# A change to a kernel

A Trainium2 kernel in Tile. Each change is traced through the code before it is run; then its result is given, and at the end why.

## The inputs

From the reference program:

~~~python
D_MODEL = 2048
BATCH = 1
SEQ = 256
DEPTH = 2
GRID_W = 64
HEAD_DIM = 128
MIX_WIDTH = D_MODEL
EPS = 1e-6
A_WIDTH = MIX_WIDTH // 2
A_GROUPS = 8
A_GROUP_DIM = A_WIDTH // A_GROUPS
CHUNK = 128
B_WIDTH = MIX_WIDTH - A_WIDTH
HYENA_ORDER = 2
HYENA_EMB = 33
HYENA_BANDS = (HYENA_EMB - 1) // 2
HYENA_FFN = 64
HYENA_TARGET = 1e-2
HYENA_FAST = 0.3
HYENA_SLOW = 1.5
AB_IN = 2 * A_WIDTH + (HYENA_ORDER + 1) * B_WIDTH
C_WIDTH = MIX_WIDTH // 2
C_HEADS = C_WIDTH // HEAD_DIM
NA_KH = 8
NA_KW = 16
D_WIDTH = MIX_WIDTH - C_WIDTH
D_HEADS = 8
D_HALF = D_WIDTH // (2 * D_HEADS)
Q_BLOCK = 128
ROPE_THETA = 10000.0
CD_IN = 3 * C_WIDTH + 3 * D_WIDTH
D_FF = 256 * ((8 * D_MODEL // 3 + 255) // 256)
N_EVEN = (DEPTH + 1) // 2
N_ODD = DEPTH // 2
kernel_name = 'hybrid_gmlp_hyena_natten_diffattn_encoder'
_first_inputs = setup_inputs
~~~

The reference program's inputs, by name, type and shape:

~~~text
x: float32 [1, 256, 2048]
norm_mix: float32 [2, 2048]
norm_ffn: float32 [2, 2048]
w_out: float32 [2, 2048, 2048]
ffn_up: float32 [2, 2048, 11264]
ffn_conv_w: float32 [2, 3, 11264]
ffn_conv_b: float32 [2, 11264]
ffn_down: float32 [2, 5632, 2048]
final_norm: float32 [2048]
ab_w_in: float32 [1, 2048, 5120]
a_vnorm: float32 [1, 1024]
a_ws: float32 [1, 8, 128, 128]
a_bs: float32 [1, 8, 128]
b_conv_w: float32 [1, 3, 3072]
b_conv_b: float32 [1, 3072]
b_filt_w1: float32 [1, 33, 64]
b_filt_b1: float32 [1, 64]
b_filt_w2: float32 [1, 64, 64]
b_filt_b2: float32 [1, 64]
b_filt_w3: float32 [1, 64, 4096]
b_filt_freq: float32 [1, 2, 64]
b_skip: float32 [1, 2, 1024]
cd_w_in: float32 [1, 2048, 6144]
c_rpb: float32 [1, 8, 15, 31]
d_lambda: float32 [1, 4, 64]
d_subln: float32 [1, 128]
~~~

## The kernel

This version passes the check below.

~~~python
import math
from collections import deque
from contextlib import ExitStack
import numpy as np
import concourse.bass as bass
import concourse.tile as tile
from concourse import mybir
from concourse.masks import make_identity
from concourse._compat import with_exitstack
F32 = mybir.dt.float32
BF16 = mybir.dt.bfloat16
F32R = mybir.dt.float32r
AF = mybir.ActivationFunctionType
ALU = mybir.AluOpType
AX = mybir.AxisListType
PSUM = bass.MemoryType.PSUM
P = 128
T = 256
NT = 2
D = 2048
NB = 512
KT = D // P
FF = 5632
EPS = 1e-6
AW = 1024
HALF = 512
MAGIC = 12582912.0
TWO_PI = 2.0 * math.pi
C1 = 6.28125
C2 = float(np.float32(TWO_PI - C1) - np.float32(0))
C2 = float((np.float32(C2).view(np.int32) & np.int32(-4096)).view(np.float32))
C3 = TWO_PI - C1 - C2
PI_LIM = 3.1415925
LAM_INIT = 0.8 - 0.6 * math.exp(-0.3 * 1)
FFN_HALVES = [(0, 6), (6, 11)]
OUT_PARTS = [(0, 12), (12, 4)]
N_RAW = 4
N_SPLIT = 4
CK = 2
LEAD_DMA = 6
LEAD_SPLIT = 2
LC_WAIT = 3
def bc(ap, pos, n):
    u = ap.unsqueeze(pos)
    shape = list(u.shape)
    shape[pos] = n
    return u.to_broadcast(shape)
@with_exitstack
def trunk(ctx: ExitStack, tc: tile.TileContext, A, out, dbg=None):
    nc = tc.nc
    ACT, DVE, PE, POOL = nc.scalar, nc.vector, nc.tensor, nc.gpsimd
    cp = ctx.enter_context(tc.tile_pool(name="cp", bufs=1))
    wp = ctx.enter_context(tc.tile_pool(name="wp", bufs=1))
    ep = ctx.enter_context(tc.tile_pool(name="ep", bufs=1))
    ps = ctx.enter_context(tc.tile_pool(name="ps", bufs=1, space=PSUM))
    uid = [0]
    def nm(s):
        uid[0] += 1
        return f"{s}{uid[0]}"
    def acc_tile():
        return ps.tile([P, NB], F32, tag="acc", name=nm("acc"), bufs=4)
    def tp_tile():
        return ps.tile([P, NB], F32, tag="tp", name=nm("tp"), bufs=4)
    def dump(key, ap):
        if dbg is not None and key in dbg:
            nc.gpsimd.dma_start(dbg[key], ap)
    chunks = []
    def plan(w, k0, nk, c0):
        for k in range(k0, k0 + nk, CK):
            chunks.append((w, k, c0))
    def plan_block(w, c0):
        plan(w, 0, KT, c0)
    w_in = [A["ab_w_in"], A["cd_w_in"]]
    IN0 = [AW, AW + NB, 0, NB]
    for h in range(2):
        IN0 += [2048 + s * 1024 + h * HALF for s in range(3)]
    IN1 = []
    for base in (0, 3072):
        for g in range(2):
            IN1 += [base + s * 1024 + g * NB for s in (2, 0, 1)]
    for layer, cols in enumerate((IN0, IN1)):
        for c0 in cols:
            plan_block(w_in[layer], c0)
        for k0, nk in OUT_PARTS:
            for n in range(4):
                plan(A["w_out"][layer], k0, nk, n * NB)
        for b0, b1 in FFN_HALVES:
            for b in range(b0, b1):
                plan_block(A["ffn_up"][layer], b * NB)
                plan_block(A["ffn_up"][layer], FF + b * NB)
            for n in range(4):
                plan(A["ffn_down"][layer], 4 * b0, 4 * (b1 - b0), n * NB)
    raws, splits = {}, {}
    st = {"dma": 0, "split": 0, "use": 0}
    def issue_dma(i):
        w, k, c0 = chunks[i]
        r = wp.tile([P, CK, NB], F32, tag="raw", name=nm("raw"), bufs=N_RAW)
        nc.sync.dma_start(
            r, w[k * P:(k + CK) * P, c0:c0 + NB].rearrange("(k p) c -> p k c", p=P))
        raws[i] = r
    def issue_split(i):
        r = raws.pop(i)
        wh = wp.tile([P, CK, NB], F32R, tag="wh", name=nm("wh"), bufs=N_SPLIT)
        wl = wp.tile([P, CK, NB], F32R, tag="wl", name=nm("wl"), bufs=N_SPLIT)
        ACT.copy(wh, r)
        DVE.tensor_tensor(wl, r, wh.bitcast(F32), ALU.subtract)
        splits[i] = (wh, wl)
    def feed(i):
        with tc.high_priority():
            while st["dma"] < min(len(chunks), i + LEAD_DMA):
                issue_dma(st["dma"])
                st["dma"] += 1
            while st["split"] < min(len(chunks), i + LEAD_SPLIT):
                issue_split(st["split"])
                st["split"] += 1
    soon, later = deque(), deque()
    BLOCKED = object()
    def step(q):
        for task in list(q):
            try:
                if next(task) is not BLOCKED:
                    return
            except StopIteration:
                q.remove(task)
                return
    def between():
        if soon:
            for _ in range(len(soon)):
                step(soon)
        elif later:
            step(later)
    def settle(upto=None):
        while soon:
            step(soon)
        while later and (upto is None or upto in later):
            step(later)
    def gemm(xs, w, k0, c0):
        accs = [acc_tile() for _ in range(NT)]
        n = len(xs)
        for j in range(0, n, CK):
            i = st["use"]
            st["use"] += 1
            feed(i)
            assert chunks[i][1:] == (k0 + j, c0), (chunks[i], k0, j, c0)
            wh, wl = splits.pop(i)
            for q in range(CK):
                xh, xl = xs[j + q]()
                for t in range(NT):
                    ts_ = slice(t * P, (t + 1) * P)
                    first, last = j + q == 0, j + q == n - 1
                    PE.matmul(accs[t], lhsT=xh[:, ts_], rhs=wh[:, q], start=first, stop=False)
                    PE.matmul(accs[t], lhsT=xh[:, ts_], rhs=wl[:, q], start=False, stop=False)
                    mm = PE.matmul(accs[t], lhsT=xl[:, ts_], rhs=wh[:, q], start=False, stop=last)
            with tc.issue_after(mm.ins):
                if j + CK < n:
                    between()
                elif later:
                    step(later)
        return accs
    class Parts:
        def __init__(self, h, l):
            self.h, self.l, self.done = h, l, set()
        def tile(self, k):
            def get():
                assert k in self.done, k
                return self.h[:, k], self.l[:, k]
            return get
        def tiles(self, n):
            return [self.tile(k) for k in range(n)]
        def wrote(self, k, n=1):
            self.done.update(range(k, k + n))
    def mm3(o, ah, al, bh, bl, start, stop):
        PE.matmul(o, lhsT=ah, rhs=bh, start=start, stop=False)
        PE.matmul(o, lhsT=ah, rhs=bl, start=False, stop=False)
        PE.matmul(o, lhsT=al, rhs=bh, start=False, stop=stop)
    def split_to(hi, lo, src):
        ACT.copy(hi, src)
        DVE.tensor_tensor(lo, src, hi.bitcast(F32), ALU.subtract)
    x_sb = cp.tile([P, NT, D], F32, tag="x", name="x_sb")
    def load_x(n):
        nc.sync.dma_start(
            x_sb[:, :, n * NB:(n + 1) * NB],
            A["x"][:, n * NB:(n + 1) * NB].rearrange("(t p) c -> p t c", p=P))
    gains = cp.tile([P, 4, KT], F32, tag="gains", name="gains")
    with tc.high_priority():
        nc.sync.dma_start(gains, A["gains"])
        for n in range(4):
            load_x(n)
            if n < 2:
                for _ in range(2):
                    issue_dma(st["dma"])
                    st["dma"] += 1
    ident = cp.tile([P, P], F32, tag="ident", name="ident")
    make_identity(nc, ident)
    nhalf = cp.tile([P, 16], F32, tag="nhalf", name="nhalf")
    POOL.memset(nhalf, -0.5)
    ones = cp.tile([P, 1], F32, tag="ones", name="ones")
    POOL.memset(ones, 1.0)
    hth = cp.tile([P, KT, T], F32R, tag="hth", name="hth")
    htl = cp.tile([P, KT, T], F32R, tag="htl", name="htl")
    def rsqrt_to(dst, ssq, n, width):
        m = ep.tile([P, width], F32, tag="rsq", name=nm("rsq"), bufs=2)
        DVE.tensor_scalar(m, ssq, 1.0 / n, EPS, op0=ALU.mult, op1=ALU.add)
        POOL.tensor_tensor(dst, m, nhalf[:, :width], ALU.pow)
    def e_tile():
        return ep.tile([P, NB], F32, tag="e", name=nm("e"), bufs=3)
    def junk_tile():
        return ep.tile([P, NB], BF16, tag="junk", name=nm("junk"), bufs=1)
    class Norm:
        def __init__(self, gi):
            self.gi = gi
            self.ss = ep.tile([P, NT, 4], F32, tag="ss", name=nm("ss"), bufs=2)
            self.h = Parts(hth, htl)
        def squares(self, n):
            for t in range(NT):
                ACT.activation(junk_tile(), x_sb[:, t, n * NB:(n + 1) * NB], AF.Square,
                               accum_out=self.ss[:, t, n:n + 1])
        def turn(self, n):
            for j in range(2):
                tp = tp_tile().rearrange("p (k t) -> p k t", k=2)
                for q in range(2):
                    kt = 4 * n + 2 * j + q
                    for t in range(NT):
                        PE.transpose(tp[:, q, t * P:(t + 1) * P],
                                     x_sb[:, t, kt * P:(kt + 1) * P], ident)
                for q in range(2):
                    kt = 4 * n + 2 * j + q
                    g = gains[:, self.gi, kt:kt + 1]
                    self.last = ACT.activation(hth[:, kt], tp[:, q], AF.Copy, scale=g)
                    DVE.scalar_tensor_tensor(htl[:, kt], tp[:, q], g, hth[:, kt].bitcast(F32),
                                             op0=ALU.mult, op1=ALU.subtract)
                    self.h.wrote(kt)
        def turn_soon(self, n):
            def run():
                self.turn(n)
                yield
            soon.append(run())
        def finish(self):
            s = ep.tile([P, NT], F32, tag="ssum", name=nm("ssum"), bufs=2)
            DVE.tensor_reduce(s, self.ss, AX.X, ALU.add)
            self.rs = ep.tile([P, NT], F32, tag="rs", name=nm("rs"), bufs=2)
            rsqrt_to(self.rs, s, D, NT)
    def add_residual(accs, n):
        for t in range(NT):
            xs = x_sb[:, t, n * NB:(n + 1) * NB]
            DVE.tensor_tensor(xs, accs[t], xs, ALU.add)
    def evac(accs, rs):
        es = []
        for t in range(NT):
            e = e_tile()
            ACT.activation(e, accs[t], AF.Copy, scale=rs[:, t:t + 1])
            es.append(e)
        return es
    def transposed(es):
        tps = []
        for j in range(2):
            tp = tp_tile().rearrange("p (k t) -> p k t", k=2)
            for q in range(2):
                f = 2 * j + q
                for t in range(NT):
                    PE.transpose(tp[:, q, t * P:(t + 1) * P], es[t][:, f * P:(f + 1) * P], ident)
            tps.append(tp)
        return tps
    def dwconv(es, cw, base, dst):
        tps = transposed(es)
        for f in range(4):
            tp = tps[f // 2][:, f % 2]
            w = cw[:, base + f]
            d = dst[:, f]
            ACT.activation(d, tp, AF.Identity, bias=w[:, 3:4], scale=w[:, 1:2])
            DVE.scalar_tensor_tensor(d[:, 1:T], tp[:, 0:T - 1], w[:, 0:1], d[:, 1:T],
                                     op0=ALU.mult, op1=ALU.add)
            DVE.scalar_tensor_tensor(d[:, 0:T - 1], tp[:, 1:T], w[:, 2:3], d[:, 0:T - 1],
                                     op0=ALU.mult, op1=ALU.add)
    def out_proj(layer, mix, waits, norm):
        for part, (k0, nk) in enumerate(OUT_PARTS):
            settle(waits[part])
            xs = [mix[k // 4].tile(k % 4) for k in range(k0, k0 + nk)]
            for n in range(4):
                accs = gemm(xs, A["w_out"][layer], k0, n * NB)
                add_residual(accs, n)
                if part == 1:
                    norm.squares(n)
                    norm.turn_soon(n)
    def ffn(layer, pre, norm, each):
        with tc.tile_pool(name=f"ffn{layer}", bufs=1) as fp:
            g = Parts(fp.tile([P, 24, T], F32R, tag="gth", name=nm("gth")),
                      fp.tile([P, 24, T], F32R, tag="gtl", name=nm("gtl")))
            cw = fp.tile([P, 2 * FF // P, 4], F32, tag="cw", name=nm("cw"))
            nc.gpsimd.dma_start(cw, A["ffn_conv"][layer])
            pair = []
            def glu(es, s, c0, k):
                d = fp.tile([P, 4, T], F32, tag=f"cv{s}", name=nm("cv"), bufs=2)
                dwconv(es, cw, c0 // P, d)
                pair.append(d)
                if s == 0:
                    ACT.activation(d, d, AF.Silu)
                else:
                    gt, vt = pair
                    pair.clear()
                    DVE.tensor_tensor(gt, gt, vt, ALU.mult)
                    split_to(g.h[:, k:k + 4], g.l[:, k:k + 4], gt)
                    g.wrote(k, 4)
                yield
            for part, (b0, b1) in enumerate(FFN_HALVES):
                g.done.clear()
                for b in range(b0, b1):
                    for s in range(2):
                        c0 = s * FF + b * NB
                        accs = gemm(pre.h.tiles(KT), A["ffn_up"][layer], 0, c0)
                        if part == 0 and b == 0 and s == 0:
                            pre.finish()
                        soon.append(glu(evac(accs, pre.rs), s, c0, 4 * (b - b0)))
                for n in range(4):
                    accs = gemm(g.tiles(4 * (b1 - b0)), A["ffn_down"][layer], 4 * b0, n * NB)
                    add_residual(accs, n)
                    if part == 1:
                        norm.squares(n)
                        each(n)
            settle()
    def layer0(pre, norm):
        with ExitStack() as es_:
            mp = es_.enter_context(tc.tile_pool(name="mix0", bufs=1))
            def mt(shape, tag, dt=F32, bufs=1):
                return mp.tile(shape, dt, tag=tag, name=nm(tag), bufs=bufs)
            def mix_tile(i):
                return Parts(mt([P, 4, T], f"mh{i}", F32R), mt([P, 4, T], f"ml{i}", F32R))
            mix = [mix_tile(i) for i in range(3)]
            w_in = A["ab_w_in"]
            fsm = mt([P, 4], "fsm")
            nc.scalar.dma_start(fsm, A["filt_small"])
            w1 = mt([33, 64], "w1")
            nc.scalar.dma_start(w1, A["b_filt_w1"])
            w2 = mt([64, P], "w2")
            nc.scalar.dma_start(w2, A["filt_w2"])
            zt = mt([33, T], "ko")
            nc.scalar.dma_start(zt, A["filt_z"])
            fh = mt([P, 4, P], "fh", F32R)
            fl = mt([P, 4, P], "fl", F32R)
            gh = mt([P, 4, T], "gh", F32R)
            gl = mt([P, 4, T], "gl", F32R)
            for tl, key in ((fh, "dft_f_hi"), (fl, "dft_f_lo"), (gh, "dft_g_hi"), (gl, "dft_g_lo")):
                nc.gpsimd.dma_start(tl, A[key])
            hcw = mt([P, 24, 4], "hcw")
            nc.gpsimd.dma_start(hcw, A["hy_conv"])
            skip = mt([P, 2, 8], "skip")
            nc.gpsimd.dma_start(skip, A["hy_skip"])
            avg = mt([P, AW], "w")
            nc.gpsimd.dma_start(avg, A["a_vnorm"].partition_broadcast(P))
            wst = mt([P, 8, P], "tm")
            nc.gpsimd.dma_start(wst, A["a_wst"])
            bst = mt([P, 8], "bst")
            nc.gpsimd.dma_start(bst, A["a_bst"])
            CQ = 256
            hs = mt([P, T], "hs")
            hd = mt([P, T], "hd")
            def filt_mlp():
                h = zt
                for i, w in enumerate((w1, w2)):
                    r = P if i else 64
                    pt = tp_tile()[:r, :T]
                    PE.matmul(pt, lhsT=w, rhs=h, start=True, stop=True)
                    a = mt([r, T], "uv")
                    DVE.tensor_scalar(a, pt, fsm[:r, i:i + 1], fsm[:r, 2 + i:3 + i],
                                      op0=ALU.add, op1=ALU.mult)
                    m = mt([r, T], "zh")
                    DVE.tensor_scalar(m, a, 1.0 / TWO_PI, MAGIC, op0=ALU.mult, op1=ALU.add)
                    DVE.tensor_scalar(m, m, MAGIC, None, op0=ALU.subtract)
                    for c in (C1, C2, C3):
                        DVE.scalar_tensor_tensor(a, m, -c, a, op0=ALU.mult, op1=ALU.add)
                    DVE.tensor_scalar(a, a, PI_LIM, -PI_LIM, op0=ALU.min, op1=ALU.max)
                    h = hs if i else mt([64, T], "zl")
                    ACT.activation(h, a, AF.Sin)
                    yield
                    yield
                DVE.memset(hs[64:, 0:1], 0.0)
                DVE.tensor_scalar(hd[:64], hs[:64], -1.0, None, op0=ALU.mult)
                DVE.tensor_copy(hd[64:], hs[64:])
            def forward(ah, al, per):
                pe, po = (tp_tile().rearrange("p (j c) -> p j c", j=2) for _ in range(2))
                for p, o in ((1, po), (0, pe)):
                    for r in range(2):
                        i = (p, r) if per else (p,)
                        mm3(o[:, r], fh[:, 2 * p + r], fl[:, 2 * p + r],
                            ah[(slice(None),) + i], al[(slice(None),) + i], True, True)
                return pe, po
            def butterfly(pe, po, dst):
                t = mt([P, 2, CQ], "ko")
                ACT.copy(t, po)
                DVE.tensor_tensor(dst[:, 0], pe, t, ALU.add)
                DVE.tensor_tensor(dst[:, 1], pe, t, ALU.subtract)
            def filt_unit(half, order, kq, rn):
                for pc in range(2):
                    c0 = half * HALF + pc * CQ
                    win = mt([P, 2, CQ], "uh")
                    nc.scalar.dma_start(win, A["decay"][:, :, c0:c0 + CQ])
                    w3 = mt([P, CQ], "ul")
                    nc.scalar.dma_start(w3, A["filt_w3"][:, order, c0:c0 + CQ])
                    sd = mt([P, 2, 2, CQ], "uv")
                    sdh = mt([P, 2, 2, CQ], "zh", F32R)
                    sdl = mt([P, 2, 2, CQ], "zl", F32R)
                    ha = mt([P, CQ], "ha")
                    has = []
                    for p in range(2):
                        pt = tp_tile().rearrange("p (j c) -> p j c", j=2)
                        for j, h in enumerate((hs, hd)):
                            PE.matmul(pt[:, j], lhsT=h[:, p * P:(p + 1) * P], rhs=w3,
                                      start=True, stop=True)
                        DVE.tensor_tensor(sd[:, p], pt, bc(win[:, p], 1, 2), ALU.mult)
                        split_to(sdh[:, p], sdl[:, p], sd[:, p])
                        ab = mt([P, 2, CQ], "ko")
                        ACT.activation(ab, sd[:, p], AF.Abs)
                        has.append(ab[:, 0] if p else ha)
                        DVE.tensor_tensor(has[p], ab[:, 0], ab[:, 1], ALU.max)
                    yield
                    yield
                    pn = tp_tile()
                    for q in range(2):
                        for p in range(2):
                            PE.matmul(pn[:, q:q + 1], lhsT=has[p][:, q * P:(q + 1) * P], rhs=ones,
                                      start=p == 0, stop=p == 1)
                    nrm = mt([P, 2], "nrm")
                    DVE.tensor_scalar(nrm, pn[:, :2], 256.0, None, op0=ALU.mult)
                    DVE.reciprocal(rn[:, 2 * pc:2 * pc + 2], nrm)
                    pe, po = forward(sdh, sdl, True)
                    butterfly(pe, po, kq[pc])
                    yield
            def long_conv(half, order, u, kq, rn, dst):
                def back(pc, wh, wl):
                    py = tp_tile().rearrange("p (q s) -> p q s", q=2)
                    for q in range(2):
                        cs = slice(q * P, (q + 1) * P)
                        for i, r in ((0, 0), (1, 0), (0, 1), (1, 1)):
                            mm3(py[:, q], wh[:, i, r, cs], wl[:, i, r, cs],
                                gh[:, 2 * i + r], gl[:, 2 * i + r], i + r == 0, i + r == 2)
                        f = 2 * pc + q
                        ACT.activation(dst[:, f], u[:, f], AF.Copy,
                                       scale=skip[:, order, 4 * half + f:4 * half + f + 1])
                        dv = dst[:, f].rearrange("p (s two) -> p two s", two=2)
                        DVE.scalar_tensor_tensor(dv, py[:, q].rearrange("p (two s) -> p two s", two=2), rn[:, f:f + 1], dv,
                                                 op0=ALU.mult, op1=ALU.add)
                for pc in range(2):
                    uh = mt([P, 2, CQ], "uh", F32R)
                    ul = mt([P, 2, CQ], "ul", F32R)
                    tu = tp_tile().rearrange("p (j c) -> p j c", j=2)
                    for q in range(2):
                        uv_ = u[:, 2 * pc + q].rearrange("p (s two) -> p two s", two=2)
                        for p in range(2):
                            PE.transpose(tu[:, p, q * P:(q + 1) * P], uv_[:, p], ident)
                    split_to(uh, ul, tu)
                    yield
                    pe, po = forward(uh, ul, False)
                    uv = mt([P, 2, 2, CQ], "uv")
                    butterfly(pe, po, uv)
                    k = kq[pc]
                    w = mt([P, 2, 2, CQ], "w")
                    tm = mt([P, 2, 2, CQ], "tm")
                    DVE.tensor_tensor(tm, k, uv, ALU.mult)
                    DVE.tensor_tensor(w[:, :, 0], tm[:, :, 0], tm[:, :, 1], ALU.add)
                    DVE.tensor_tensor(tm[:, :, 0], k[:, :, 0], uv[:, :, 1], ALU.mult)
                    DVE.tensor_tensor(tm[:, :, 1], k[:, :, 1], uv[:, :, 0], ALU.mult)
                    DVE.tensor_tensor(w[:, :, 1], tm[:, :, 0], tm[:, :, 1], ALU.subtract)
                    wh = mt([P, 2, 2, CQ], "zh", F32R)
                    wl = mt([P, 2, 2, CQ], "zl", F32R)
                    split_to(wh, wl, w)
                    for _ in range(LC_WAIT):
                        yield
                    back(pc, wh, wl)
                    yield
            def spatial(n, gu, gv):
                for j in range(2):
                    sp = tp_tile().rearrange("p (g t c) -> p g t c", g=2, t=2)
                    for q in range(2):
                        g = 2 * j + q
                        PE.matmul(sp[:, q], lhsT=wst[:, 4 * n + g],
                                  rhs=gv[:, :, g * P:(g + 1) * P], start=True, stop=True)
                        us = gu[:, :, g * P:(g + 1) * P]
                        DVE.scalar_tensor_tensor(us, sp[:, q], bst[:, 4 * n + g:4 * n + g + 1], us,
                                                 op0=ALU.add, op1=ALU.mult)
                yield
                yield
                for j, tp in enumerate(transposed([gu[:, t] for t in range(NT)])):
                    split_to(mix[n].h[:, 2 * j:2 * j + 2], mix[n].l[:, 2 * j:2 * j + 2], tp)
                mix[n].wrote(0, 4)
                yield
            later.append(filt_mlp())
            kqs, rns = {}, {}
            def filt(half, order, tags):
                kq = [mt([P, 2, 2, CQ], tg) for tg in tags]
                rn = mt([P, 4], f"rn{half}{order}")
                kqs[half, order], rns[half, order] = kq, rn
                yield from filt_unit(half, order, kq, rn)
            later.append(filt(0, 0, ("ka0", "ka1")))
            later.append(filt(0, 1, ("kb0", "kb1")))
            later.append(filt(1, 0, ("mh3", "ml3")))
            gvs = []
            ssv = mt([P, NT, 2], "ssv")
            for n in range(2):
                accs = gemm(pre.h.tiles(KT), w_in, 0, AW + n * NB)
                if n == 0:
                    pre.finish()
                gv = mt([P, NT, NB], ("cx0", "cx1")[n])
                for t in range(NT):
                    ACT.activation(gv[:, t], accs[t], AF.Gelu, scale=pre.rs[:, t:t + 1])
                    ACT.activation(junk_tile(), gv[:, t], AF.Square, accum_out=ssv[:, t, n:n + 1])
                gvs.append(gv)
            sv = mt([P, NT], "sv")
            DVE.tensor_reduce(sv, ssv, AX.X, ALU.add)
            rsv = mt([P, NT], "rsv")
            rsqrt_to(rsv, sv, AW, NT)
            for n in range(2):
                for t in range(NT):
                    DVE.scalar_tensor_tensor(gvs[n][:, t], gvs[n][:, t], rsv[:, t:t + 1],
                                             avg[:, n * NB:(n + 1) * NB],
                                             op0=ALU.mult, op1=ALU.mult)
            for n in range(2):
                accs = gemm(pre.h.tiles(KT), w_in, 0, n * NB)
                gu = mt([P, NT, NB], "cx2")
                for t in range(NT):
                    ACT.activation(gu[:, t], accs[t], AF.Gelu, scale=pre.rs[:, t:t + 1])
                later.appendleft(spatial(n, gu, gvs[n]))
            mix.append(None)
            def conv_task(es, s, half, cx):
                d = mt([P, 4, T], f"cx{s}")
                dwconv(es, hcw, s * 8 + half * 4, d)
                cx[("u", 0) if s == 0 else s] = d
                yield
            def filt_late(half, order, tags):
                while (0, 0) not in convolved:
                    yield BLOCKED
                yield from filt(half, order, tags)
            def order_task(half, order, cx):
                while ("u", order) not in cx:
                    yield BLOCKED
                u = cx["u", order]
                yield from long_conv(half, order, u, kqs[half, order], rns[half, order], u)
                convolved.add((half, order))
                while order + 1 not in cx:
                    yield BLOCKED
                d = cx[order + 1]
                DVE.tensor_tensor(d, d, u, ALU.mult)
                if order == 0:
                    cx["u", 1] = d
                else:
                    if half == 1:
                        mix[3] = mix_tile(3)
                    m = mix[2 + half]
                    split_to(m.h, m.l, d)
                    m.wrote(0, 4)
                yield
            cxs = [{}, {}]
            convolved = set()
            mark = order_task(0, 1, cxs[0])
            later.append(order_task(0, 0, cxs[0]))
            later.append(filt_late(1, 1, ("ka0", "ka1")))
            later.append(mark)
            later.append(order_task(1, 0, cxs[1]))
            later.append(order_task(1, 1, cxs[1]))
            for half in range(2):
                for s in range(3):
                    accs = gemm(pre.h.tiles(KT), w_in, 0, 2048 + s * 1024 + half * HALF)
                    soon.append(conv_task(evac(accs, pre.rs), s, half, cxs[half]))
            out_proj(0, mix, (mark, None), norm)
    def layer1(pre, norm):
        with ExitStack() as es_:
            mp = es_.enter_context(tc.tile_pool(name="mix1", bufs=1))
            def mt(shape, tag, dt=F32, bufs=1):
                return mp.tile(shape, dt, tag=tag, name=nm(tag), bufs=bufs)
            mix = [Parts(mt([P, 4, T], f"mh{i}", F32R), mt([P, 4, T], f"ml{i}", F32R))
                   for i in range(4)]
            w_in = A["cd_w_in"]
            rope = mt([P, NT, 2, 64], "rope")
            nc.gpsimd.dma_start(rope, A["rope"])
            sub = mt([P, 1], "sub")
            nc.gpsimd.dma_start(sub, A["d_subln"].rearrange("(p o) -> p o", o=1))
            subs = mt([P, 1], "subs")
            DVE.tensor_scalar(subs, sub, 1.0 - LAM_INIT, None, op0=ALU.mult)
            lp = mt([P, 2, 2, 64], "lp")
            nc.gpsimd.dma_start(lp, A["d_lambda"].partition_broadcast(P))
            lpr = mt([P, 2, 64], "lpr")
            DVE.tensor_tensor(lpr, lp[:, :, 0], lp[:, :, 1], ALU.mult)
            le = mt([P, 2], "le")
            DVE.tensor_reduce(le, lpr, AX.X, ALU.add)
            ACT.activation(le, le, AF.Exp)
            lam = mt([P, 1], "lam")
            DVE.tensor_tensor(lam, le[:, 0:1], le[:, 1:2], ALU.subtract)
            DVE.tensor_scalar(lam, lam, LAM_INIT, None, op0=ALU.add)
            def pv_split(src):
                tp = tp_tile().rearrange("p (k t) -> p k t", k=2)
                for kt in range(2):
                    for t in range(NT):
                        PE.transpose(tp[:, kt, t * P:(t + 1) * P],
                                     src[:, t, kt * P:(kt + 1) * P], ident)
                ph = mt([P, 2, T], "ph", F32R)
                pl = mt([P, 2, T], "pl", F32R)
                split_to(ph, pl, tp)
                return ph, pl
            def split_v(accs):
                vh = mt([P, NT, NB], "vh", F32R, 2)
                vl = mt([P, NT, NB], "vl", F32R, 2)
                for t in range(NT):
                    ACT.activation(vh[:, t], accs[t], AF.Copy, scale=pre.rs[:, t:t + 1])
                    DVE.scalar_tensor_tensor(vl[:, t], accs[t], pre.rs[:, t:t + 1],
                                             vh[:, t].bitcast(F32), op0=ALU.mult, op1=ALU.subtract)
                return vh, vl
            def turn_qk(es, name, dst, rotary):
                th = mt([P, 4, T], name + "h", F32R)
                tl = mt([P, 4, T], name + "l", F32R)
                if rotary:
                    rot = []
                    for t, e in enumerate(es):
                        ev = e.rearrange("p (m two d) -> p m two d", two=2, d=32)
                        a = mt([P, 8, 2, 32], "ra", F32, 2)
                        b = mt([P, 8, 2, 32], "rb")
                        cos = rope[:, t, 0].rearrange("p (two d) -> p two d", two=2)
                        sin = rope[:, t, 1].rearrange("p (two d) -> p two d", two=2)
                        DVE.tensor_tensor(a, ev, bc(cos, 1, 8), ALU.mult)
                        for i in range(2):
                            DVE.tensor_tensor(b[:, :, i], ev[:, :, 1 - i], bc(sin[:, i], 1, 8), ALU.mult)
                        DVE.tensor_tensor(a, a, b, ALU.add)
                        rot.append(a.rearrange("p m two d -> p (m two d)"))
                    es = rot
                dst[name] = None
                if rotary:
                    yield
                    yield
                for j, tp in enumerate(transposed(es)):
                    split_to(th[:, 2 * j:2 * j + 2], tl[:, 2 * j:2 * j + 2], tp)
                dst[name] = th, tl
                yield
            def load_bias(head):
                bias = mt([P, NT, 4, 64], "bias", F32, 2)
                for r in range(4):
                    nc.gpsimd.dma_start(bias[(r % 2) * 64:(r % 2) * 64 + 64, r // 2],
                                        A["rpb_band"][head, :, 3 - r:7 - r])
                return bias.rearrange("p t r c -> p t (r c)")
            sc_c = float(np.float32(128.0 ** -0.5))
            sc_d = float(np.float32(64.0 ** -0.5))
            def na_heads(g, dst):
                while dst.get("k") is None:
                    yield BLOCKED
                (qh, ql), (kh, kl), (vh, vl) = dst["q"], dst["k"], dst["v"]
                for hh in range(4):
                    bias = load_bias(4 * g + hh)
                    sc = tp_tile().rearrange("p (t k) -> p t k", t=2)
                    for t in range(NT):
                        ts_ = slice(t * P, (t + 1) * P)
                        mm3(sc[:, t], qh[:, hh, ts_], ql[:, hh, ts_], kh[:, hh], kl[:, hh], True, True)
                    s_sb = mt([P, NT, T], "s0", F32, 2)
                    DVE.scalar_tensor_tensor(s_sb, sc, sc_c, bias, op0=ALU.mult, op1=ALU.add)
                    nmx = mt([P, NT], "nmx", F32, 2)
                    DVE.tensor_reduce(nmx, s_sb, AX.X, ALU.max, negate=True)
                    sm = mt([P, NT], "sm", F32, 2)
                    for t in range(NT):
                        ACT.activation(s_sb[:, t], s_sb[:, t], AF.Exp, bias=nmx[:, t:t + 1],
                                       accum_out=sm[:, t:t + 1])
                    rc = mt([P, NT], "rc", F32, 2)
                    DVE.reciprocal(rc, sm)
                    for t in range(NT):
                        DVE.tensor_scalar(s_sb[:, t], s_sb[:, t], rc[:, t:t + 1], None, op0=ALU.mult)
                    yield
                    yield
                    ph, pl = pv_split(s_sb)
                    yield
                    ov = tp_tile()[:, :T]
                    for kt in range(2):
                        hs_ = slice(hh * P, (hh + 1) * P)
                        mm3(ov, vh[:, kt, hs_], vl[:, kt, hs_], ph[:, kt], pl[:, kt], kt == 0, kt == 1)
                    split_to(mix[g].h[:, hh], mix[g].l[:, hh], ov)
                    mix[g].wrote(hh)
                    yield
            def da_heads(g, dst):
                while dst.get("k") is None:
                    yield BLOCKED
                (qh, ql), (kh, kl), (vh, vl) = dst["q"], dst["k"], dst["v"]
                ob = mt([P, NT, 4, P], "ob")
                for hh in range(4):
                    es, rcs = [], []
                    for m in range(2):
                        rws = slice(64 * m, 64 * m + 64)
                        sc = tp_tile().rearrange("p (t k) -> p t k", t=2)
                        for t in range(NT):
                            ts_ = slice(t * P, (t + 1) * P)
                            mm3(sc[:, t], qh[rws, hh, ts_], ql[rws, hh, ts_],
                                kh[rws, hh], kl[rws, hh], True, True)
                        nmx = mt([P, NT], "nmx", F32, 2)
                        DVE.tensor_reduce(nmx, sc, AX.X, ALU.max, negate=True)
                        nms = mt([P, NT], "nms", F32, 2)
                        DVE.tensor_scalar(nms, nmx, sc_d, None, op0=ALU.mult)
                        sm = mt([P, NT], "sm", F32, 2)
                        e = mt([P, NT, T], f"s{m}", F32, 2)
                        for t in range(NT):
                            ACT.activation(e[:, t], sc[:, t], AF.Exp, bias=nms[:, t:t + 1], scale=sc_d,
                                           accum_out=sm[:, t:t + 1])
                        rc = mt([P, NT], f"rc{m}", F32, 2)
                        DVE.reciprocal(rc, sm)
                        es.append(e)
                        rcs.append(rc)
                    DVE.tensor_scalar(rcs[1], rcs[1], lam, None, op0=ALU.mult)
                    for t in range(NT):
                        DVE.tensor_scalar(es[1][:, t], es[1][:, t], rcs[1][:, t:t + 1], None, op0=ALU.mult)
                        DVE.scalar_tensor_tensor(es[0][:, t], es[0][:, t], rcs[0][:, t:t + 1], es[1][:, t],
                                                 op0=ALU.mult, op1=ALU.subtract)
                    yield
                    yield
                    ph, pl = pv_split(es[0])
                    yield
                    ov = tp_tile().rearrange("p (t q d) -> p t q d", t=2, q=2)[:, :, 0]
                    for t in range(NT):
                        ts_ = slice(t * P, (t + 1) * P)
                        for kt in range(2):
                            hs_ = slice(hh * P, (hh + 1) * P)
                            mm3(ov[:, t], ph[:, kt, ts_], pl[:, kt, ts_], vh[:, kt, hs_], vl[:, kt, hs_],
                                kt == 0, kt == 1)
                    ACT.copy(ob[:, :, hh], ov)
                    yield
                so = mt([P, NT, 4], "so")
                for t in range(NT):
                    for hh in range(4):
                        ACT.activation(junk_tile()[:, :P], ob[:, t, hh], AF.Square,
                                       accum_out=so[:, t, hh:hh + 1])
                ro = mt([P, NT, 4], "ro")
                rsqrt_to(ro.rearrange("p t h -> p (t h)"), so.rearrange("p t h -> p (t h)"), P, 8)
                for t in range(NT):
                    for hh in range(4):
                        DVE.tensor_scalar(ob[:, t, hh], ob[:, t, hh], ro[:, t, hh:hh + 1], None, op0=ALU.mult)
                yield
                yield
                m = mix[2 + g]
                for j, tp in enumerate(transposed([ob[:, t].rearrange("p h d -> p (h d)") for t in range(NT)])):
                    k = 2 * j
                    ACT.activation(m.h[:, k:k + 2], tp, AF.Copy, scale=subs)
                    DVE.scalar_tensor_tensor(m.l[:, k:k + 2], tp, subs, m.h[:, k:k + 2].bitcast(F32),
                                             op0=ALU.mult, op1=ALU.subtract)
                m.wrote(0, 4)
                yield
            marks = []
            for base, heads in ((0, na_heads), (3072, da_heads)):
                for g in range(2):
                    dst = {}
                    for s, name in ((2, "v"), (0, "q"), (1, "k")):
                        accs = gemm(pre.h.tiles(KT), w_in, 0, base + s * 1024 + g * NB)
                        if base == 0 and g == 0 and name == "v":
                            pre.finish()
                        if name == "v":
                            dst["v"] = split_v(accs)
                        else:
                            soon.append(turn_qk(evac(accs, pre.rs), name, dst, base > 0))
                    h = heads(g, dst)
                    later.append(h)
                    marks.append(h)
            out_proj(1, mix, (marks[2], None), norm)
    n0, n1, n2, n3, n4 = Norm(0), Norm(1), Norm(2), Norm(3), Norm(None)
    n0.turn(0)
    def start():
        for n in range(1, 4):
            n0.turn(n)
            yield
        with tc.issue_after(n0.last.ins):
            for n in range(4):
                n0.squares(n)
    soon.append(start())
    layer0(n0, n1)
    dump("x1", x_sb)
    ffn(0, n1, n2, n2.turn_soon)
    dump("x2", x_sb)
    layer1(n2, n3)
    dump("x3", x_sb)
    fin = ctx.enter_context(tc.tile_pool(name="fin", bufs=1))
    fg = fin.tile([P, D], F32, tag="fg", name="fg")
    nc.gpsimd.dma_start(fg, A["final_norm"].partition_broadcast(P))
    def gained(n):
        if n < 3:
            for t in range(NT):
                xs = x_sb[:, t, n * NB:(n + 1) * NB]
                DVE.tensor_tensor(xs, xs, fg[:, n * NB:(n + 1) * NB], ALU.mult)
    ffn(1, n3, n4, gained)
    n4.finish()
    rs = n4.rs
    for n in (3, 0, 1, 2):
        for t in range(NT):
            xs = x_sb[:, t, n * NB:(n + 1) * NB]
            if n == 3:
                DVE.scalar_tensor_tensor(xs, xs, rs[:, t:t + 1], fg[:, n * NB:(n + 1) * NB],
                                         op0=ALU.mult, op1=ALU.mult)
            elif t == 0:
                ACT.activation(xs, xs, AF.Copy, scale=rs[:, t:t + 1])
            else:
                DVE.tensor_scalar(xs, xs, rs[:, t:t + 1], None, op0=ALU.mult)
            q = nc.sync if t else nc.scalar
            q.dma_start(out[t * P:(t + 1) * P, n * NB:(n + 1) * NB], xs)
def _round12(a):
    b = a.astype(np.float32).view(np.uint32).astype(np.uint64)
    b = b + 0x7FF + ((b >> 12) & 1)
    return (b & 0xFFFFF000).astype(np.uint32).view(np.float32)
def _constants():
    f4 = np.float32
    c = {}
    f = np.arange(128) + 0.5
    s = np.arange(128)
    ff = np.empty((P, 4, P))
    gg = np.empty((P, 4, 2, P))
    for p in range(2):
        ang = np.pi * np.outer(2 * s + p, f) / 256.0
        for r, fn in enumerate((np.cos, np.sin)):
            ff[:, 2 * p + r] = fn(ang)
            gg[:, r, p] = fn(ang).T
            gg[:, 2 + r, p] = (1 - 2 * p) * fn(ang).T
    for key, m in (("dft_f", ff), ("dft_g", gg.reshape(P, 4, T))):
        hi = _round12(m.astype(f4))
        c[key + "_hi"] = hi
        c[key + "_lo"] = _round12((m - hi).astype(f4))
    order = np.concatenate([np.arange(0, T, 2), np.arange(1, T, 2)])
    t = (np.arange(T, dtype=f4) / f4(T - 1)).astype(f4)
    w = (f4(2.0 * math.pi) * np.arange(T, dtype=f4) / f4(T)).astype(f4)
    st = np.arange(15, dtype=f4) / f4(15)
    bands = np.append(f4(1e-4) * (f4(1) - st) + f4(15) * st, f4(15)).astype(f4)
    wb = (w[:, None] * bands[None]).astype(f4)
    z = np.concatenate([t[:, None], np.cos(wb), -np.sin(wb)], axis=1).astype(f4)
    c["filt_z"] = np.ascontiguousarray(z[order].T)
    mx, mn = math.log(1e-2) / 0.3, math.log(1e-2) / 1.5
    st = np.arange(1023, dtype=f4) / f4(1023)
    deltas = np.abs(np.append(f4(mn) * (f4(1) - st) + f4(mx) * st, f4(mx)).astype(f4))
    dec = np.exp(-t[:, None] * deltas).astype(f4)
    c["decay"] = np.ascontiguousarray(dec[order].reshape(2, P, 1024).transpose(1, 0, 2))
    inv = (f4(1) / (f4(10000.0) ** (np.arange(32, dtype=f4) * f4(2.0) / f4(64)))).astype(f4)
    ang = (np.arange(T, dtype=f4)[:, None] * inv[None]).astype(f4)
    co, si = np.cos(ang).astype(f4), np.sin(ang).astype(f4)
    rope = np.stack([np.concatenate([co, co], 1), np.concatenate([-si, si], 1)], 1)
    c["rope"] = np.ascontiguousarray(rope.reshape(2, P, 2, 64).transpose(1, 0, 2, 3))
    return c
def _arrays(inp):
    i = {k: np.asarray(v) for k, v in inp.items()}
    a = _constants()
    def col(v):
        return v.reshape(-1, P).T
    a["x"] = i["x"][0]
    a["gains"] = np.stack([col(i["norm_mix"][0]), col(i["norm_ffn"][0]),
                           col(i["norm_mix"][1]), col(i["norm_ffn"][1])], 1)
    a["w_out"] = i["w_out"]
    a["ffn_up"] = i["ffn_up"]
    a["ffn_down"] = i["ffn_down"]
    a["ab_w_in"] = i["ab_w_in"][0]
    a["cd_w_in"] = i["cd_w_in"][0]
    a["final_norm"] = i["final_norm"]
    def conv(w, b):
        return np.concatenate([w, b[None]], 0).reshape(4, -1, P).transpose(2, 1, 0)
    a["ffn_conv"] = np.stack([conv(i["ffn_conv_w"][l], i["ffn_conv_b"][l]) for l in range(2)])
    a["hy_conv"] = conv(i["b_conv_w"][0], i["b_conv_b"][0])
    a["hy_skip"] = i["b_skip"][0].reshape(2, 8, P).transpose(2, 0, 1)
    small = np.stack([i["b_filt_b1"][0], i["b_filt_b2"][0],
                      i["b_filt_freq"][0, 0], i["b_filt_freq"][0, 1]], 1)
    a["filt_small"] = np.concatenate([small, small], 0)
    a["b_filt_w1"] = i["b_filt_w1"][0]
    w2 = i["b_filt_w2"][0]
    a["filt_w2"] = np.concatenate([w2, w2], 1)
    a["filt_w3"] = i["b_filt_w3"][0].reshape(64, 2, 2, 1024).transpose(2, 0, 1, 3).reshape(P, 2, 1024)
    a["a_vnorm"] = i["a_vnorm"][0]
    a["a_wst"] = i["a_ws"][0].transpose(2, 0, 1)
    a["a_bst"] = i["a_bs"][0].T
    a["rpb_band"] = np.full((8, 64, 7, 64), -1e30, np.float32)
    for c in range(64):
        c0 = min(max(c - 8, 0), 64 - 16)
        a["rpb_band"][:, c, :, c0:c0 + 16] = i["c_rpb"][0][:, 4:11, c0 - c + 15:c0 - c + 31]
    a["d_lambda"] = i["d_lambda"][0].reshape(2, 2, 64)
    a["d_subln"] = i["d_subln"][0]
    return {k: np.ascontiguousarray(v) for k, v in a.items()}
def kernel(**inputs):
    import concourse.bacc as bacc
    from concourse.bass_utils import run_bass_kernel_spmd
    nc = bacc.Bacc("TRN2", target_bir_lowering=False, num_devices=1)
    host = _arrays(inputs)
    arrays, aps = {}, {}
    for k, v in host.items():
        arrays[f"in_{k}"] = v
        aps[k] = nc.dram_tensor(f"in_{k}", v.shape, mybir.dt.from_np(v.dtype), kind="ExternalInput").ap()
    o = nc.dram_tensor("out_0", (T, D), F32, kind="ExternalOutput").ap()
    with tile.TileContext(nc) as tc:
        trunk(tc, aps, o)
    r = run_bass_kernel_spmd(nc, [arrays], core_ids=[0])
    return r.results[0]["out_0"].reshape(1, T, D)
~~~

## The check

Each version is built for the chip and then run in the instruction-level simulator with its race detector on. The run must end, and the outputs must be finite and agree with the reference within bounds. A version can fail by a data race, a semaphore race, a deadlock, NaN or inf, wrong values, a read of memory that it has not written, or a refusal by the build. The simulator fills memory that was never written with NaN and refuses most reads of bytes that still belong to an earlier tile. Tile gives a tile its slot at its first write; tiles of one tag take their slots in the order in which the code first writes them, while other ready work may be reordered; a deadlock over slots is found when the kernel is built.

## Change 1, to the kernel above

~~~diff
--- before.py
+++ after.py
@@ -124,10 +124,9 @@
                 q.remove(task)
                 return
     def between():
-        if soon:
-            for _ in range(len(soon)):
-                step(soon)
-        elif later:
+        for _ in range(len(soon)):
+            step(soon)
+        if later:
             step(later)
     def settle(upto=None):
         while soon:
@@ -183,9 +182,10 @@
             A["x"][:, n * NB:(n + 1) * NB].rearrange("(t p) c -> p t c", p=P))
     gains = cp.tile([P, 4, KT], F32, tag="gains", name="gains")
     with tc.high_priority():
-        nc.sync.dma_start(gains, A["gains"])
         for n in range(4):
             load_x(n)
+            if n == 0:
+                nc.sync.dma_start(gains, A["gains"])
             if n < 2:
                 for _ in range(2):
                     issue_dma(st["dma"])
@@ -201,7 +201,7 @@
     def rsqrt_to(dst, ssq, n, width):
         m = ep.tile([P, width], F32, tag="rsq", name=nm("rsq"), bufs=2)
         DVE.tensor_scalar(m, ssq, 1.0 / n, EPS, op0=ALU.mult, op1=ALU.add)
-        POOL.tensor_tensor(dst, m, nhalf[:, :width], ALU.pow)
+        return POOL.tensor_tensor(dst, m, nhalf[:, :width], ALU.pow)
     def e_tile():
         return ep.tile([P, NB], F32, tag="e", name=nm("e"), bufs=3)
     def junk_tile():
@@ -239,7 +239,7 @@
             s = ep.tile([P, NT], F32, tag="ssum", name=nm("ssum"), bufs=2)
             DVE.tensor_reduce(s, self.ss, AX.X, ALU.add)
             self.rs = ep.tile([P, NT], F32, tag="rs", name=nm("rs"), bufs=2)
-            rsqrt_to(self.rs, s, D, NT)
+            return rsqrt_to(self.rs, s, D, NT)
     def add_residual(accs, n):
         for t in range(NT):
             xs = x_sb[:, t, n * NB:(n + 1) * NB]
@@ -328,29 +328,25 @@
             mix = [mix_tile(i) for i in range(3)]
             w_in = A["ab_w_in"]
             fsm = mt([P, 4], "fsm")
-            nc.scalar.dma_start(fsm, A["filt_small"])
             w1 = mt([33, 64], "w1")
-            nc.scalar.dma_start(w1, A["b_filt_w1"])
             w2 = mt([64, P], "w2")
-            nc.scalar.dma_start(w2, A["filt_w2"])
             zt = mt([33, T], "ko")
-            nc.scalar.dma_start(zt, A["filt_z"])
             fh = mt([P, 4, P], "fh", F32R)
             fl = mt([P, 4, P], "fl", F32R)
             gh = mt([P, 4, T], "gh", F32R)
             gl = mt([P, 4, T], "gl", F32R)
-            for tl, key in ((fh, "dft_f_hi"), (fl, "dft_f_lo"), (gh, "dft_g_hi"), (gl, "dft_g_lo")):
-                nc.gpsimd.dma_start(tl, A[key])
             hcw = mt([P, 24, 4], "hcw")
-            nc.gpsimd.dma_start(hcw, A["hy_conv"])
             skip = mt([P, 2, 8], "skip")
-            nc.gpsimd.dma_start(skip, A["hy_skip"])
             avg = mt([P, AW], "w")
-            nc.gpsimd.dma_start(avg, A["a_vnorm"].partition_broadcast(P))
             wst = mt([P, 8, P], "tm")
-            nc.gpsimd.dma_start(wst, A["a_wst"])
             bst = mt([P, 8], "bst")
-            nc.gpsimd.dma_start(bst, A["a_bst"])
+            def load_constants():
+                for tl, key in ((fsm, "filt_small"), (w1, "b_filt_w1"), (w2, "filt_w2"), (zt, "filt_z"),
+                                (fh, "dft_f_hi"), (fl, "dft_f_lo"), (wst, "a_wst"), (bst, "a_bst")):
+                    nc.gpsimd.dma_start(tl, A[key])
+                nc.gpsimd.dma_start(avg, A["a_vnorm"].partition_broadcast(P))
+                for tl, key in ((hcw, "hy_conv"), (skip, "hy_skip"), (gh, "dft_g_hi"), (gl, "dft_g_lo")):
+                    nc.gpsimd.dma_start(tl, A[key])
             CQ = 256
             hs = mt([P, T], "hs")
             hd = mt([P, T], "hd")
@@ -393,9 +389,9 @@
                 for pc in range(2):
                     c0 = half * HALF + pc * CQ
                     win = mt([P, 2, CQ], "uh")
-                    nc.scalar.dma_start(win, A["decay"][:, :, c0:c0 + CQ])
+                    nc.gpsimd.dma_start(win, A["decay"][:, :, c0:c0 + CQ])
                     w3 = mt([P, CQ], "ul")
-                    nc.scalar.dma_start(w3, A["filt_w3"][:, order, c0:c0 + CQ])
+                    nc.gpsimd.dma_start(w3, A["filt_w3"][:, order, c0:c0 + CQ])
                     sd = mt([P, 2, 2, CQ], "uv")
                     sdh = mt([P, 2, 2, CQ], "zh", F32R)
                     sdl = mt([P, 2, 2, CQ], "zl", F32R)
@@ -483,13 +479,16 @@
                     split_to(mix[n].h[:, 2 * j:2 * j + 2], mix[n].l[:, 2 * j:2 * j + 2], tp)
                 mix[n].wrote(0, 4)
                 yield
-            later.append(filt_mlp())
             kqs, rns = {}, {}
             def filt(half, order, tags):
                 kq = [mt([P, 2, 2, CQ], tg) for tg in tags]
                 rn = mt([P, 4], f"rn{half}{order}")
                 kqs[half, order], rns[half, order] = kq, rn
                 yield from filt_unit(half, order, kq, rn)
+            gate = mt([P, 1], "gate")
+            with tc.issue_after(POOL.tensor_copy(gate, x_sb[:, 0, D - 1:]).ins):
+                load_constants()
+            later.append(filt_mlp())
             later.append(filt(0, 0, ("ka0", "ka1")))
             later.append(filt(0, 1, ("kb0", "kb1")))
             later.append(filt(1, 0, ("mh3", "ml3")))
~~~

### Trace

1. Hunks, in order.
 - `between()`: after stepping `soon`, it now also steps `later` once. This moves generator work and therefore the trace order of tags `tp`, `uv`, `zh`, `zl`, `ko`, `uh`, `ul`, `w`, `tm`, `cx0..2`, `qh/ql/kh/kl`, `s0`.
 - `gains` DMA moves behind `load_x(0)` on the sync queue.
 - `rsqrt_to` and `Norm.finish` return an instruction.
 - Fourteen constant loads move into `load_constants()`, all on gpsimd.
 - `win` (tag `uh`) and `w3` (tag `ul`) loads move from scalar to gpsimd.
 - A new `gate` tile [P,1] is copied from `x_sb[:, 0, D - 1:]` on POOL. The loads are traced inside `issue_after` of that copy, and `later.append(filt_mlp())` follows.

2. Does any gemm ask for a part before it is written? `get()` asserts `k in self.done`. `n0.turn(0)` gives k 0..3. In the first gemm, the betweens after j=0, 2, 4 run `start()`: turn(1), turn(2), turn(3), giving k up to 15. The one after j=6 traces the four `squares`. Reads are k=2 at j=2, k=6 at j=6, k=14 at j=14. The number of `soon` steps per between is still `range(len(soon))`, so nothing in `soon` moves later. `pre.finish()` comes after the gemm, and `ss` is written by then. Closed.

3. Does the gains move leave a reader ahead of its writer? `nc.sync.dma_start(gains, A["gains"])` is traced in the `n == 0` trip, before `n0.turn(0)`, which reads `gains[:, self.gi, kt:kt + 1]`. Tile sees the write first and puts the wait in. The four `raw` slots receive chunks 0..3, so no DMA in that block waits for a slot and `load_x(3)` always goes out.

4. Are the new returns harmful? Neither function is a generator, and callers discard the value. Closed.

5. Who writes each constant before its first reader? Readers are `filt_mlp` (`fsm`, `w1`, `w2`, `zt`), `forward` (`fh`, `fl`), `back` (`gh`, `gl`, `skip`), `dwconv` (`hcw`), `spatial` (`wst`, `bst`) and the `rsv` product (`avg`). All are generators resumed in a gemm or code after the first gemm, and `load_constants()` is called before any of those gemms. Every name in the old list is present: 4 scalar loads, 4 DFT, `hcw`, `skip`, `avg`, `wst`, `bst`. The loops cover 8, 1 and 4, so 13 in all. This corrects the fourteen of step 1; none is missing.
 Shapes: `filt_z` is [33,256] for `zt`, `a_wst` [128,8,128] for `wst`, `filt_small` [128,4] for `fsm`.

6. Are the loads legal on gpsimd? The F32-to-F32R ones were already there. The Trainium skill's DMA page lets casts run only on SWDGE and forbids only the plain transpose there. The moved ones are plain copies into SBUF. Pool descriptors grow by copies of at most 128 partitions each, with contiguous last dims.

7. `gate`: `x_sb[:, 0, D - 1:]` is column 2047, shape [P,1] F32, in SBUF, a legal POOL operand. Its writer is `load_x(3)`, covering columns 1536..2047, traced earlier. Later `add_residual` writes to that column are WAR against this copy and are tracked. `gate` is written and never read; its only accessor is the copy. `issue_after` adds edges from later POOL instructions to an earlier one, so those edges point backwards only. The copy waits only for a sync DMA that waits for nothing from POOL. No cycle.

8. Could the delayed constants lock PSUM slots? In the first between, turn(1) takes two `tp` tiles and `filt_mlp` takes one, whose matmul needs `w1` and `zt`. These need `gate`, which needs x part 3. Turn(2) then wants more `tp` slots. Part 3's DMA depends on no `tp` tile, so the chain ends in a free DMA. Each resumed segment consumes its own `tp` tiles before yielding (`split_to(uh, ul, tu)`, `butterfly`, `DVE.tensor_scalar(nrm, pn[:, :2], ...)`), so no `tp` tile is carried over a yield.

9. Does the extra `later` step mix owners of single-slot tags? `step` always takes the first unblocked task, so tasks interleave only at `BLOCKED` or through `appendleft(spatial)`.
 - `spatial` uses `tp`, `gu`, `gv`, `wst`, `bst` and `mix`, apart from `tp` none of the filter tags, so cutting into a half-done `filt` is harmless, `ab` in `ko` included.
 - `wst` (`tm`) and `avg` (`w`): `spatial(1)` stands leftmost and finishes in the next gemm before `order_task(0,0)` can reach `mt(..., "tm")`; `avg` is read before.
 - `gu` of n=1 takes `cx2` after gemm n=1. `spatial(0)` needs 4 resumptions and gets 8.
 - `cx0`: the half-0 `d` is written in the s=1 gemm; `gvs[0]` was last read by `spatial(0)`. `cx1`: `spatial(1)` gets 8 steps in the s=0 gemm, before `conv_task` s=1. Closed.

10. Can `order_task` outrun its inputs? `order_task(0,0)` waits for `("u", 0)`, then for `cx[1]`. `filt_late(1,1)` waits for `(0, 0)` in `convolved`, so `ka0/ka1` are rewritten only after their last read. While task (0,0) is blocked on `cx[1]`, `filt_late` may run; on resumption (0,0) only multiplies `d` by `u`, touching no filter tag. `order_task(0,1)` stands behind `filt_late`. `kqs[1,1]` exists before (1,1), because `filt_late` precedes it and is unblocked. `mix_tile(3)` reuses `mh3/ml3` after `kqs[1,0]` was read. Half 1's writes to `cx0..2` now find half 0's convolutions at least as far along as before.

11. Layer 1, `qh` with one slot. `na_heads(0)` reads `qh` last in resumption 13 (head 3). In group 1's v gemm, the first between steps the k turn, sets `dst["k"]`, then already resumes the head. That gives 8 resumptions in v and 8 in q, 16 before the k gemm's first between writes the new `qh`. 13 < 16. For `da_heads(0)`, `dst["k"]` is set at the third between: 5+1 in v, 8 in q, 14 in all, again past 13 before the rotary q turn writes `qh`. `dst["q"]` is set in the k gemm before `dst["k"]`. `vh/vl` have two slots.

12. `e` has 3 slots and its readers sit in `soon`, whose pace is unchanged. `settle(mark)` drains up to the same task, and mix 0..2 are written then. In the ffn `later` is empty, since `settle(None)` emptied it, so that part is unaltered.

13. `win` and `w3` on POOL wait for release of the previous `uh`/`ul`. Could a POOL instruction queued behind them be needed for that release? The candidate is `rsqrt_to`'s pow for `rs` or `rsv`. Previous `uh`/`ul` readers are the filter's multiply and matmul or `forward`, fed by `hs`, `fh` and `u`. `u` needs `pre.rs` through `evac`, but no filter load is behind a `u` reader except `filt_late`'s, traced after `rs` was computed. Completion waits come from tile tracking. Closed.

14. Space in layer 0, bytes per partition: `wp` 49152; `cp` 50016; `ep` 7424; `mix0` large tiles 103424 and small ones 1536. The sum is 211552, against about 208 KiB. `gate` adds 32, giving 211584. It fits, about 1,200 to spare.

15. Weighing: no fault was found. The riskiest new access is the earlier `later` work against single-slot tags, closed by `for task in list(q)` taking the first unblocked task and by counts 13 < 14 and 13 < 16. The next is the gate chain, closed by `load_x(3)` waiting for no slot. Remaining doubt lies in slot scheduling of the denser interleaving. The forecast is a pass.

Verdict before the run: it passes the check (chance of passing: 88 in 100).

### Result

The version passed the check.

## Why change 1 passed

A near version deadlocked:

~~~text
DeadlockException: Deadlock detected!
Tile cx1508_2392 (needed by I-2403, InstActivation from kernel.py::271) is waiting for a slot of tag 'cx1' of pool 'mix0' (bufs=1); all of that tag's slots are held by cx1358_1629.
Tile cx2546_2613 (needed by I-2624, InstActivation from kernel.py::271) is waiting for a slot of tag 'cx2' of pool 'mix0' (bufs=1); all of that tag's slots are held by cx2402_1899.
Tile tp549_2636 (needed by I-2637, InstMatmult from kernel.py::173) is waiting for a slot of tag 'tp' of pool 'ps' (bufs=4); all of that tag's slots are held by tp509_2393, tp510_2398, tp547_2614, tp548_2619.
[cut]
~~~

From that version to this one:

~~~diff
--- before.py
+++ after.py
@@ -125,8 +125,7 @@
                 return
     def between():
-        if soon:
-            for _ in range(len(soon)):
-                step(soon)
-        elif later:
+        for _ in range(len(soon)):
+            step(soon)
+        if later:
             step(later)
     def settle(upto=None):
@@ -391,7 +390,7 @@
                     c0 = half * HALF + pc * CQ
                     win = mt([P, 2, CQ], "uh")
-                    nc.sync.dma_start(win, A["decay"][:, :, c0:c0 + CQ])
+                    nc.gpsimd.dma_start(win, A["decay"][:, :, c0:c0 + CQ])
                     w3 = mt([P, CQ], "ul")
-                    nc.sync.dma_start(w3, A["filt_w3"][:, order, c0:c0 + CQ])
+                    nc.gpsimd.dma_start(w3, A["filt_w3"][:, order, c0:c0 + CQ])
                     sd = mt([P, 2, 2, CQ], "uv")
                     sdh = mt([P, 2, 2, CQ], "zh", F32R)
@@ -487,4 +486,11 @@
                 kqs[half, order], rns[half, order] = kq, rn
                 yield from filt_unit(half, order, kq, rn)
+            gate = mt([P, 1], "gate")
+            with tc.issue_after(POOL.tensor_copy(gate, x_sb[:, 0, D - 1:]).ins):
+                load_constants()
+            later.append(filt_mlp())
+            later.append(filt(0, 0, ("ka0", "ka1")))
+            later.append(filt(0, 1, ("kb0", "kb1")))
+            later.append(filt(1, 0, ("mh3", "ml3")))
             gvs = []
             ssv = mt([P, NT, 2], "ssv")
@@ -492,10 +498,5 @@
                 accs = gemm(pre.h.tiles(KT), w_in, 0, AW + n * NB)
                 if n == 0:
-                    with tc.issue_after(pre.finish().ins):
-                        load_constants()
-                    later.append(filt_mlp())
-                    later.append(filt(0, 0, ("ka0", "ka1")))
-                    later.append(filt(0, 1, ("kb0", "kb1")))
-                    later.append(filt(1, 0, ("mh3", "ml3")))
+                    pre.finish()
                 gv = mt([P, NT, NB], ("cx0", "cx1")[n])
                 for t in range(NT):
~~~

The easiest place to break is the reuse of `cx1` and `cx2`, one slot each, by half 1's `dwconv` while half 0's convolutions still need them.

`order_task(0,1)` uses `cx1` as `u` and reads `cx2` at its 11th resumption. Half 1's s=1 `conv_task` writes `cx1` at the first between of the s=2 gemm. Its s=2 task is run by `settle`, which empties `soon` first.

Here every 16-tile input gemm gives `later` 8 steps, 7 through the separate `if later:` and one after its last chunk. By hand count, `order_task(0,1)` gets 5 resumptions in half 1's s=0 gemm and reaches its 11th at the sixth step of the s=1 gemm. Two steps are spare.

In the near version `elif later:` loses 2 steps per gemm to a conv task, leaving 6, and its filters start one gemm later. `order_task(0,1)` then has 3 resumptions when cx1508 is traced and 9 when cx2546 is. The 10th is `back`, whose `mm3` fits tp549. All four `tp` slots are held, and the holders fit the two convs that wait for `cx1358` and `cx2402`. `cx1358` cannot be released before `back` runs: a cycle.

The tile-to-task mapping comes from recounting names and steps; the cycle itself is the message's. The rule, first writes in code order, is in the stated check.

The trace in hindsight. The forecast was right. The deciding step is 10: "Half 1's writes to `cx0..2` now find half 0's convolutions at least as far along as before." That is true, but it is a comparison without a count. If half 1's `cx1` write is not to wait for a later-traced reader, 11 resumptions must come by the end of half 1's s=1 gemm, and this is met with two steps spare. That is sufficient, not necessary: by the same hand count the kernel before the change, which passes, has only 5 there, but it reaches 11 before `settle` traces the s=2 conv, so the two convs never hold all four `tp` slots ahead of `back`.

Step 15 misplaces the risk: "closed by `for task in list(q)` ... and by counts 13 < 14 and 13 < 16". Those counts hold for `qh`; the tight reuse is `cx1`. The space sum of step 14 and the resumption counts of steps 9 and 11 recount correctly. The pass settles step 15's slot doubt for the build and simulator, not for a chip.

To carry over. When a change alters how often queued generators are resumed, count resumptions until the last reader of each one-slot tag against the point where the next owner's first write is traced, including the order in which `settle` drains the queues.
